# A change to a kernel

A Trainium2 kernel in raw Bass. Each change is traced through the code before it is run; then its result is given, and at the end why.

## The inputs

From the reference program:

~~~python
D_MODEL = 2048
BATCH = 1
SEQ = 256
DEPTH = 1
N_MIXERS = 4
GROUP_WIDTH = D_MODEL // N_MIXERS
GDN_HEADS = 4
GDN_HEAD_DIM = GROUP_WIDTH // GDN_HEADS
MLSTM_HEADS = 4
MLSTM_HEAD_DIM = GROUP_WIDTH // MLSTM_HEADS
RGLRU_BLOCKS = 4
RGLRU_BLOCK_DIM = GROUP_WIDTH // RGLRU_BLOCKS
RGLRU_C = 8.0
RWKV_HEAD_DIM = 64
RWKV_HEADS = GROUP_WIDTH // RWKV_HEAD_DIM
RWKV_DECAY_LORA = 64
RWKV_A_LORA = 64
RWKV_GATE_LORA = 128
CONV_WIDTH = 4
CHUNK = 64
FFN_HIDDEN = -(-8 * D_MODEL // (3 * 256)) * 256
NORM_EPS = 1e-6
RWKV_LN_EPS = 64e-5
GDN_COLS = 4 * GROUP_WIDTH + 2 * GDN_HEADS
MLSTM_COLS = 4 * GROUP_WIDTH + 2 * MLSTM_HEADS
RGLRU_COLS = 2 * GROUP_WIDTH
RWKV_COLS = 3 * GROUP_WIDTH + RWKV_DECAY_LORA + RWKV_A_LORA + RWKV_GATE_LORA
IN_COLS = GDN_COLS + MLSTM_COLS + RGLRU_COLS + RWKV_COLS
MIXER_SPLITS = [GDN_COLS, GDN_COLS + MLSTM_COLS, GDN_COLS + MLSTM_COLS + RGLRU_COLS]
_first_inputs = first_inputs
_narrow_inputs = first_inputs
MEM_LEN = 256
def setup_inputs(seed=0):
    out = dict(first_inputs(seed))
    for name, value in second_inputs(seed + 1).items():
        if name != "x":
            out[name + "_2"] = value
    return out
def setup_inputs(seed=0):
    import zlib
    import numpy as np
    out = dict(_drawn_inputs(seed))
    spreads = {}
    factors = {'mem_2': 8.0,
     'norm_in_g_2': 8.0,
     'norm_mem_g_2': 8.0,
     'w_in_2': 8.0,
     'w_mem_kv_2': 8.0,
     'w_proj_a_2': 8.0,
     'w_proj_b_2': 8.0,
     'w_proj_m_2': 8.0,
     'w_out_2': 8.0}
    for name, (base, spread) in spreads.items():
        noise = np.random.default_rng([zlib.crc32(name.encode()), seed]).standard_normal(out[name].shape)
        drawn = base * np.exp(spread * noise) if base else spread * noise
        out[name] = __import__('jax').numpy.asarray(drawn.astype(out[name].dtype))
    for name, factor in factors.items():
        out[name] = (out[name] * factor).astype(out[name].dtype)
    return out
~~~

## The kernel

This version passes the check below. Parts that the changes do not touch are left out, as marked.

~~~python
from collections import namedtuple
from contextlib import ExitStack
from functools import partial
import numpy as np
import concourse.bass as bass
from concourse import mybir
ALU = mybir.AluOpType
# ... lines 8 to 13 stand in the diff
T = 256
FFN = 5632
NG = FFN // 512
NRAW = 3
NSPL = 4
LEAD = 4
LATE = {256: 2, 512: 1}
LAM = float(np.exp(-0.5))
C_ID, C_ONE, C_BD, C_SI, C_SS, C_BSS, C_BSI, C_M1, C_M1T = range(9)
C_LV = 9
NCM = C_LV + 6
C_TRI, C_UP, C_TRI4, C_MOD4, C_TRI16, C_MOD16 = range(6)
def constants():
# ... lines 27 to 49 left out
    half = 64
    inv = (np.float32(10000.0) ** (-np.arange(half, dtype=np.float32) / np.float32(half))).astype(np.float32)
    ang = np.arange(T, dtype=np.float32)[:, None] * inv[None, :]
# ... lines 53 to 61 left out
def layouts(I):
    def by_dim(a):
        return np.ascontiguousarray(a.T.reshape(16, 128, T).transpose(1, 0, 2))
    tab, at = np.zeros((128, 3 * 128), np.float32), [0, 0]
    for it in PARAMS:
        if it is None:
            at = [at[0] + 1, 0]
            continue
# ... lines 70 to 83 left out
    def tick(self, *name):
        self.n += 1
        if name:
            assert self.value.setdefault(name, self.n) == self.n, name
        return self.sem, 1
    def at(self, *name):
        return self.sem, self.value[name]
    def now(self):
        return self.sem, self.n
class Guess(Mark):
    def at(self, *name):
        return self.sem, self.value.get(name, 1)
# ... lines 96 to 101 left out
        before = self.order[self.n - n] if self.n >= n else None
# ... lines 103 to 105 left out
    def of(self, *name):
        return self.tiles[self.place[name]]
    def free(self, mark, *name):
        self.empty[name] = mark
# ... lines 110 to 116 left out
class Lane:
# ... lines 118 to 121 left out
        for _ in range(n):
# ... lines 123 to 135 left out
    def stage(self, name):
        n, halts = 0, self.counts.setdefault(name, [])
# ... lines 138 to 156 left out
        for _ in self.stage(name):
# ... lines 158 to 175 left out
        for n, _ in enumerate(self.stage(name)):
# ... lines 177 to 190 left out
    for _ in L.stage("rglru"):
# ... lines 192 to 198 left out
    for _ in split:
# ... lines 200 to 202 left out
        for n, _ in enumerate(L.stage(f"mix{m}")):
# ... lines 204 to 209 left out
    for _ in L.stage("mem"):
# ... lines 211 to 243 left out
    for _ in L.stage("xf"):
# ... lines 245 to 263 left out
def program(nc, I, out):
    ctx = ExitStack()
    with ctx:
# ... lines 267 to 284 left out
        AR = sb("AR", [128, NAR])
# ... lines 286 to 288 left out
        def v3(o, a, b):
            return AR[:, o:o + a * b].rearrange("p (a b) -> p a b", a=a)
        def bc(ap, n):
            return ap.unsqueeze(1).broadcast_to([128, n, ap.shape[-1]])
        def mask(k):
            return cm[:, 128 * k:128 * (k + 1)]
        def half(c):
            return slice(64 * c, 64 * c + 64)
        def wide(tile, c):
# ... lines 298 to 303 left out
        def every(ap, b, odd):
            return ap.rearrange("p n (j o b) -> p n j o b", o=2, b=b)[:, :, :, odd, :]
        def packed(bank, c, b):
            return bank[half(c), 0:256].rearrange("p (n j b) -> p n j b", n=8, b=b)
        def packed4(bank, b):
            return bank[:, 0:128].rearrange("p (n j b) -> p n j b", n=4, b=b)
# ... lines 310 to 341 left out
        RU = MVo + 1024
        RW_ = 1 + T
        SC = (RU + 14 * RW_ + 7) // 8 * 8
# ... lines 345 to 375 left out
        cb = v3(SC + 9728 + 2 * T, 8, 64)
        B_ID, B_SS, B_M1T, B_LV = range(4)
# ... lines 378 to 389 left out
        pcol, at = {}, [0, 0]
# ... lines 391 to 494 left out
        def tensor(e, S, ring, lane):
# ... lines 496 to 498 left out
            rw_p, rw_a, rw_v, ml_p, ml_a, ml_v = (S[n] for n in ("rw_p", "rw_a", "rw_v", "ml_p", "ml_a", "ml_v"))
            gd_p, gd_a, gd_v, rg_p, rg_a, rg_v = (S[n] for n in ("gd_p", "gd_a", "gd_v", "rg_p", "rg_a", "rg_v"))
# ... lines 501 to 650 left out
            def square(L):
# ... lines 652 to 655 left out
                for tt in range(2):
                    t = m1(b[:, ts(tt)], rm[:, tt:tt + 1].broadcast_to([128, 128]), ident, tt == 0)
# ... lines 658 to 663 left out
            def bcast(mk, name, o):
                for h in range(0, 4, 2):
                    b = take(*name, h)
                    for j in range(2):
                        for tt in range(2):
                            t = e.transpose(b[:, 256 * j + 128 * tt:256 * j + 128 * tt + 128],
                                            gcol[:, tt, o + h + j:o + h + j + 1].broadcast_to([128, 128]), ident)
                    t.then_inc(*mk.tick(*name, h))
            def invert(mp, mv, ma, key, of, GT, X, XTr, T1, levels, pace):
                def eight(name, lhs, rhs, b):
                    banks = [take(*key, *name, c) for c in range(2)]
                    for n in range(8):
                        for c in range(2):
                            o = banks[c][half(c), 64 * n:64 * n + 64] if b is None else packed(banks[c], c, b)[:, n, :, :]
                            t = m1(o, lhs[c][:, n, :], rhs[c][:, n, :] if b is None else rhs[c][:, n, :, :], n == 0)
                            if n == 7:
                                t.then_inc(*mp.tick(*key, *name, c))
                G_, X_, XT_, T_ = ([of(tile, c) for c in range(2)] for tile in (GT, X, XTr, T1))
                yield pace
                for lv in range(levels):
                    b = 2 << lv
                    for c in range(2):
                        e.wait_ge(*mv.at(*key, "x", lv - 1, c))
# ... lines 687 to 693 stand in the diff
                    yield pace
            def invert_heads(mp, mv, ma, key, GT, X, XTr, T1, levels, pace):
                G_, X_, XT_, T_ = tiles_of(GT, X, XTr, T1)
                order = [(k, par, c) for k in range(4) for par in range(2) for c in range(2)]
                def done(t, k, par, c, *name):
                    if k == 3 and par:
                        t.then_inc(*mp.tick(*key, *name, c))
                yield pace
                for lv in range(levels):
                    b = 2 << lv
                    for c in range(2):
                        e.wait_ge(*mv.at(*key, "x", lv - 1, c))
                    banks = [take(*key, "m1", lv, r) for r in range(2)]
                    for k, par, c in order:
                        t = m1(banks[c ^ par][half(c), 64 * k:64 * k + 64], G_(k, par, c), X_(k, par, c), k == 0)
# ... lines 709 to 715 stand in the diff
                        if step == "m2":
                            t = m1(packed4(banks[c], b)[half(c ^ par), k, :, :], XT_(k, par, c),
                                   every(T_(k, par, c).unsqueeze(1), b, 0)[:, 0, :, :], k == 0)
                        else:
                            t = m1(packed(banks[c], c, b)[:, 4 * par + k, :, :], T_(k, par, c),
                                   every(XT_(k, par, c).unsqueeze(1), b, 1)[:, 0, :, :], k == 0 and par == 0)
                        done(t, k, par, c, step, lv)
                    yield pace
            def join(mp, mv, key, GT, X, XTr, T1, pace):
# ... lines 725 to 727 left out
                for n in range(8):
                    t = m1(b[z, 64 * n:64 * n + 64], GT[a, n, z], X[a, n, a], n == 0)
                t.then_inc(*mp.tick(*key, "m1", "j"))
                yield pace
                b = take(*key, "m3", "j")
                e.wait_ge(*mv.at(*key, "t1", "j"))
                for n in range(8):
                    t = m1(b[a, 64 * n:64 * n + 64], T1[z, n, a], XTr[z, n, z], n == 0)
                t.then_inc(*mp.tick(*key, "m3", "j"))
                yield pace
            def sums(mp, ma, key, tiles, heads=1):
                b = take(*key, "s")
                ind = ones[:, 0:1] if heads == 1 else mask(C_BD)[:, 0:128:64]
                for k, tile in enumerate(tiles):
                    if k % 2 == 0:
                        e.wait_ge(*ma.at(*key, k))
# ... lines 744 to 747 left out
                t.then_inc(*mp.tick(*key, "s"))
            def spread(mp, mv, key, n, col, heads=1):
                e.wait_ge(*mv.at(*key, "r"))
                for k in range(0, n, 2):
                    b = take(*key, "b", k)
                    for j in range(2):
                        for tt in range(2):
                            o = heads * (2 * (k + j) + tt)
                            if heads == 1:
                                t = e.transpose(b[:, 256 * j + 128 * tt:256 * j + 128 * tt + 128], col[:, o:o + 1].broadcast_to([128, 128]),
                                                ident)
                                continue
                            for h in range(heads):
                                q = slice(128 // heads * h, 128 // heads * (h + 1))
                                t = m1(b[q, 256 * j + 128 * tt:256 * j + 128 * tt + 128],
                                       col[:, o + h:o + h + 1].broadcast_to([128, 128 // heads]), ident, j == 0 and tt == 0)
                    t.then_inc(*mp.tick(*key, "b", k))
            def rwkv(L):
                bd = mask(C_BD)
# ... lines 767 to 771 left out
                e.wait_ge(*rw_a.at("sig"))
# ... lines 773 to 778 left out
                for hh in range(2):
# ... lines 780 to 809 left out
                    GT, NT, X, XR, T1 = (v3(SC + 512 * k, 8, 64) for k in (11, 12, 13, 15, 17))
# ... lines 811 to 842 left out
                    e.wait_ge(*rw_a.at(hh, "tok", 2))
# ... lines 844 to 856 left out
                    for c in range(4):
# ... lines 858 to 872 left out
                        else:
                            e.wait_ge(*rw_a.at(hh, "NV", 1))
                            e.wait_ge(*rw_v.at(hh, "inv", "xt", 4, 1))
# ... lines 876 to 883 left out
                        e.wait_ge(*rw_a.at(hh, "Z", c))
# ... lines 885 to 894 left out
                    e.wait_ge(*rw_a.at(hh, "Z", 3))
# ... lines 896 to 914 left out
                    e.wait_ge(*rw_a.at(hh, "Y", 1))
# ... lines 916 to 921 left out
            def mlstm(L):
# ... lines 923 to 931 left out
                for h in range(4):
# ... lines 933 to 948 left out
                    if h == 0:
                        L.upto("m2")
                        e.wait_ge(*drain_a.at("m2"))
# ... lines 952 to 964 left out
            def gdn(L):
# ... lines 966 to 978 left out
                e.wait_ge(*gd_a.at("cv", 2, 3))
# ... lines 980 to 991 left out
                for w, rh in enumerate((K, Q)):
                    for g in range(2):
# ... lines 994 to 997 left out
                        t.then_inc(*gd_p.tick("ga", w, g))
# ... lines 999 to 1004 left out
                for ch in range(2):
                    if ch:
# ... lines 1007 to 1010 left out
                        t.then_inc(*gd_p.tick("KS"))
# ... lines 1012 to 1014 left out
                    e.wait_ge(*gd_v.at("inv", "xt", "j"))
                    for h in range(4):
                        t = m1(b[:, ts(h)], XR8[:, 2 * h + ch, :], R[:, h, :], h == 0)
                    t.then_inc(*gd_p.tick("vn", ch))
                    yield 4.5
                    if ch == 0:
                        b = take("gd", "S")
                        e.wait_ge(*gd_a.at("vn", 0))
                        for h in range(4):
                            t = m1(b[:, ts(h)], Kt[:, h, :], VN[0][:, h, :], h == 0)
                        t.then_inc(*gd_p.tick("S"))
                        yield 4.5
                e.wait_ge(*gd_a.at("vn", 1))
                e.wait_ge(*pool.at("Qd"))
                for g in range(2):
# ... lines 1030 to 1036 left out
                    t.then_inc(*gd_p.tick("O", g))
# ... lines 1038 to 1047 left out
            def rglru(L):
                yield
                wv = w2s[:, :].rearrange("p (n j) -> p n j", n=4)
                X = v3(RU + 1040, 2, T)
# ... lines 1052 to 1171 left out
        def scalar(e, S, ring, lane):
# ... lines 1173 to 1175 left out
            rw_p, rw_a, rw_v, ml_p, ml_a, ml_v = (S[n] for n in ("rw_p", "rw_a", "rw_v", "ml_p", "ml_a", "ml_v"))
            gd_p, gd_a, gd_v, rg_p, rg_a, rg_v = (S[n] for n in ("gd_p", "gd_a", "gd_v", "rg_p", "rg_a", "rg_v"))
# ... lines 1178 to 1190 left out
            def drain(B):
# ... lines 1192 to 1230 left out
                for b in range(2):
# ... lines 1232 to 1249 left out
                    act(dst, src, f, scale=row[:, b:b + 1] if row is not None else 1.0).then_inc(
# ... lines 1251 to 1293 left out
            def to_hi(key, src, landed, ma, gain, put, held):
                for n in range(8):
                    held(n)
                    for j in range(2):
# ... lines 1298 to 1300 left out
                        act(put(k), src[:, k, :], ACT.Copy, scale=gain(k)).then_inc(*ma.tick("hi", k))
# ... lines 1302 to 1305 left out
            def root(mv, ma, r):
                e.wait_ge(*mv.at("ms"))
                act(r, r, ACT.Sqrt).then_inc(*ma.tick("rt"))
            def norm(L):
# ... lines 1310 to 1314 left out
                act(small[:, 126:127], small[:, 127:128], ACT.Copy).then_inc(*nx_a.tick())
                e.copy(gateS[:, 0:2048], small[:, 127:128].broadcast_to([128, 2048])).then_inc(*gt_a.tick("z"))
                e.wait_ge(s_an, 16)
                yield from to_hi("nx", x_dim, {c.start: s for c, s in zip(x_parts, s_x)}, nx_a, lambda k: pc("attn_norm", k), lambda k: nS[:, k, 0, :], lambda n: None)
# ... lines 1319 to 1327 left out
            def scan(L):
# ... lines 1329 to 1341 left out
                act(gc, gc, ACT.Exp, scale=-1.0).then_inc(*gt_a.tick())
# ... lines 1343 to 1353 left out
            def mem(L):
# ... lines 1355 to 1361 left out
                yield from to_hi("me", mem_dim, {0: s_mt}, me_a, lambda k: pc("norm_mem_g_2", k),
# ... lines 1363 to 1368 left out
                    o = (116, 112)[n // 2] + n % 2
                    act(memk, memk, ACT.Square, accum_out=small[:, o:o + 1]).then_inc(*me_a.tick("ss", n))
                yield
                root(me_v, me_a, rm)
                yield
            def lam(L):
                Eq, lam = small[:, 44:48], prm[:, pcol["rglru_lambda"]:pcol["rglru_lambda"] + 4]
                act(Eq, lam, ACT.Abs).then_inc(*rg_a.tick())
# ... lines 1377 to 1384 stand in the diff
                act(dst, dst, ACT.Sqrt).then_inc(*ma.tick(*name, "root"))
            def rwkv(L):
                L.upto("w3")
                for _ in range(2):
                    yield
                e.wait_ge(*rw_v.at("sh", 12))
                act(wU[0:64, 12, 1:], wU[0:64, 12, 1:], ACT.Tanh).then_inc(*rw_a.tick("th"))
                e.wait_ge(*rw_v.at("sh", 13))
                act(wU[:, 13, 1:], wU[:, 13, 1:], ACT.Sigmoid).then_inc(*rw_a.tick("sig"))
# ... lines 1394 to 1396 left out
                for m in range(0, 4, 2):
                    e.wait_ge(*rw_p.at("g2", m))
                    e.copy(yw[:, m:m + 2, :], ps3(ring.of("rw", "g2", m), 2)).then_inc(*rw_a.tick("g2", m))
                    ring.free(rw_a.now(), "rw", "g2", m)
                yield
                for hh in range(2):
# ... lines 1403 to 1408 left out
                    act(u3(7), kk, ACT.Square).then_inc(*rw_a.tick(hh, "kk", 0))
                    for q in range(2):
# ... lines 1411 to 1415 left out
                        t.then_inc(*rw_a.tick(hh, "lo", q))
                        ring.free(rw_a.now(), "rw", hh, "lora", q)
                    yield
                    e.wait_ge(*rw_v.at(hh, "c"))
                    act(W_, c_, ACT.Exp, scale=-LAM).then_inc(*rw_a.tick(hh, "W"))
                    act(Wi, c_, ACT.Exp, scale=LAM).then_inc(*rw_a.tick(hh, "Wi"))
                    e.wait_ge(*rw_v.at(hh, "wp0"))
                    act(Wp, Wp, ACT.Exp, scale=-LAM).then_inc(*rw_a.tick(hh, "Wp"))
                    tok3 = [v3(SC + 512 * (8 + k), 4, 128) for k in range(3)]
                    def by_token(n):
                        e.wait_ge(*rw_p.at(hh, "tok", n))
                        e.copy(tok3[n], ps3(ring.of(hh, "tok", n), 4)).then_inc(*rw_a.tick(hh, "tok", n))
                        ring.free(rw_a.now(), hh, "tok", n)
                    by_token(0)
                    square_roots(rw_v, rw_a, (hh, "kk"), col_rw)
                    yield
                    yield
                    by_token(1)
                    by_token(2)
                    for _ in range(4):
                        yield
                    for c in range(2):
                        e.wait_ge(*rw_p.at(hh, "NV", c))
                        e.copy(v2(SC + 512 * 6, 512)[half(c), :], ring.of("rw", hh, "NV", c)[half(c), :]).then_inc(
# ... lines 1440 to 1446 stand in the diff
                        if c:
                            yield
                        e.wait_ge(*rw_p.at(hh, "Z", c))
                        e.copy(Z.rearrange("p (a m t) e -> p a m t e", a=2, m=2)[p, :, :, c // 2, :],
                               ring.of("rw", hh, "Z", c)[p, 0:256].rearrange("p (a m e) -> p a m e", a=2, m=2)).then_inc(
                            *rw_a.tick(hh, "Z", c))
                        ring.free(rw_a.now(), "rw", hh, "Z", c)
# ... lines 1454 to 1456 left out
                    for par in range(2):
                        q = half(par)
                        e.wait_ge(*rw_p.at(hh, "Y", par))
                        e.copy(Y[q, :, :], ring.of("rw", hh, "Y", par)[q, :].rearrange("p (m t) -> p m t", m=2)).then_inc(
                            *rw_a.tick(hh, "Y", par))
                        ring.free(rw_a.now(), "rw", hh, "Y", par)
                    yield
                    e.wait_ge(*rw_v.at(hh, "mu"))
                    act(u3(0), u3(15), ACT.Square).then_inc(*rw_a.tick(hh, "var", 0))
                    yield
                    square_roots(rw_v, rw_a, (hh, "var"), col_rw)
                    yield
                    yield
            def conv(L, tag, src, n, pname, k0, dst, ma, mv, name, silu=True, per=2):
                for k in range(n):
                    act(dst[:, k, :], src[:, k, 0:T], *((ACT.Copy,) if silu else (ACT.Identity, pc("rglru_conv_b", k0 + k))),
                        scale=pc(pname, k0 + k)).then_inc(*ma.tick(*name, "tap", k))
                for k in range(n):
                    if silu:
                        e.wait_ge(*mv.at(*name, k))
                        act(dst[:, k, :], dst[:, k, :], ACT.Silu).then_inc(*ma.tick(*name, k))
                    if k % per == per - 1:
                        yield
            def head_norm(name, pairs, col, ma, mv):
                for k, (src, tmp) in enumerate(pairs):
                    act(tmp, src, ACT.Square).then_inc(*ma.tick(*name, 2 * k))
                square_roots(mv, ma, name, col)
            def mlstm(L):
# ... lines 1485 to 1487 left out
                for q in range(2):
# ... lines 1489 to 1493 left out
                    yield from conv(L, f"m{q}", mU[:, 4 * q:4 * q + 4, :], 4, "mlstm_conv", 4 * q, (Q, K)[q], ml_a, ml_v, ("cv", q), per=1)
# ... lines 1495 to 1499 left out
                for h in range(4):
# ... lines 1501 to 1509 left out
                    act(S_, S_, ACT.Exp, scale=-1.0).then_inc(*ml_a.tick("S", h))
                    yield
                    if h == 0:
                        L.upto("m2")
# ... lines 1514 to 1518 left out
            def gdn(L):
# ... lines 1520 to 1523 left out
                for q in range(3):
                    L.upto(f"g{q}")
                    e.wait_ge(*pool.at(f"g{q}"))
                    yield from conv(L, f"g{q}", gU[:, 4 * q:4 * q + 4, :], 4, "gdn_conv", 4 * q, cd[:, 4 * q:4 * q + 4, :],
                                    gd_a, gd_v, ("cv", q))
                    if q < 2:
                        e.wait_ge(*gd_a.at("cv", q, 3))
                        for k in (0, 2):
                            act(u4(4 + 2 * q)[:, k:k + 2, :], cd[:, 4 * q + k:4 * q + k + 2, :], ACT.Square).then_inc(
                                *gd_a.tick("qk", 4 * q + k))
                square_roots(gd_v, gd_a, ("qk",), col_gd)
# ... lines 1535 to 1537 left out
                for dst, name in ((Vt[:, 0:4, :], ("vt", 0)), (Vt[:, 4:8, :], ("vt", 1)), (Kt, ("kt",))):
                    e.wait_ge(*gd_p.at(*name))
                    e.copy(dst, ps3(ring.of(*name), 4)).then_inc(*gd_a.tick(*name))
                    ring.free(gd_a.now(), *name)
# ... lines 1542 to 1544 left out
                for dst, name in ((Gb, "gb"), (Bb, "bb")):
                    for h in range(0, 4, 2):
                        e.wait_ge(*gd_p.at(name, h))
                        e.copy(dst[:, h:h + 2, :], ps3(ring.of(name, h), 2)).then_inc(*gd_a.tick(name, h))
                        ring.free(gd_a.now(), name, h)
                e.wait_ge(*gd_v.at("dt0"))
                act(DT, DT, ACT.Exp).then_inc(*gd_a.tick("D"))
# ... lines 1552 to 1554 left out
                act(kd, kd, ACT.Exp).then_inc(*gd_a.tick("kd"))
                act(eG, gcol[:, 1, 0:4], ACT.Exp).then_inc(*gd_a.tick("eG"))
                act(Gb[:, :, 128:256], Gb[:, :, 128:256], ACT.Exp).then_inc(*gd_a.tick("Gb"))
                for _ in range(3):
                    yield
                Kt = v3(SC + 1024 * 9, 4, 128)
                e.wait_ge(*gd_a.at("kd"))
                for h in range(4):
                    t = act(Kt[:, h, :], Kt[:, h, :], ACT.Copy, scale=kd[:, h:h + 1])
# ... lines 1564 to 1570 stand in the diff
                    ring.free(gd_a.now(), "gd", "vn", ch)
                    yield
                    if ch == 0:
                        yield
                        yield
                yield
                L.upto("g3")
                e.wait_ge(*gd_v.at("O", 1))
                head_norm(("gdnrm",), [(u4(2)[:, k:k + 2, :], v3(SC + 5120, 4, T)[:, k:k + 2, :]) for k in (0, 2)], col_rw, gd_a, gd_v)
                e.wait_ge(*pool.at("g3"))
                act(mix[:, 0:4, :], mix[:, 0:4, :], ACT.Silu).then_inc(*gd_a.tick("z"))
                yield
                yield
            def gelu(L):
# ... lines 1585 to 1590 left out
                act(GA, GA, ACT.Tanh, scale=0.044715 * float(np.sqrt(2.0 / np.pi))).then_inc(*rg_a.tick("th"))
                yield
            def rglru(L):
# ... lines 1594 to 1596 left out
                X, Rr, Ii, Aa, Th = (v3(RU + 1040 + 512 * k, 2, T) for k in range(5))
                for hf in range(2):
# ... lines 1599 to 1604 left out
                    yield from conv(L, "r0", rU[:, s2, :], 2, "rglru_conv", 2 * hf, X, rg_a, rg_v, ("cv", hf), False, 1)
# ... lines 1606 to 1615 left out
                    for j in range(2):
                        t = act(Th[:, j, :], Rr[:, j, :], ACT.Tanh, scale=Lp[:, 2 * hf + j:2 * hf + j + 1])
                    for j in range(2):
                        t = act(Aa[:, j, :], Rr[:, j, :], ACT.Exp, scale=Ln[:, 2 * hf + j:2 * hf + j + 1])
# ... lines 1620 to 1638 left out
            def split1(q):
                def go(L):
                    for k in range(4 * q, 4 * q + 4):
                        e.wait_ge(*tr_p.at("x1", k))
                        act(xS[:, k, 0, :], ring.of("x1", k)[:, 0:T], ACT.Copy, scale=pc("ffn_norm", k)).then_inc(
# ... lines 1644 to 1647 left out
            def split2(q):
                def go(L):
                    e.wait_ge(*st_v.at("gg"))
                    for k in range(4 * q, 4 * q + 4):
                        e.wait_ge(*tr_p.at("x2", k))
                        act(nS[:, k, 0, :], ring.of("x2", k)[:, 0:T], ACT.Copy, scale=gg[:, k:k + 1]).then_inc(*sp_a.tick("x2", k))
# ... lines 1654 to 1711 left out
            def final(L):
                act(small[:, 126:127], small[:, 127:128], ACT.Sqrt).then_inc(*fn_a.tick())
                for tt in range(2):
# ... lines 1715 to 1719 left out
                    act(o, o, ACT.Copy, scale=r4[:, tt:tt + 1]).then_inc(*fn_a.tick("ot", tt))
# ... lines 1721 to 1731 left out
        def vector(e, S, ring, lane):
# ... lines 1733 to 1735 left out
            rw_p, rw_a, rw_v, ml_p, ml_a, ml_v = (S[n] for n in ("rw_p", "rw_a", "rw_v", "ml_p", "ml_a", "ml_v"))
            gd_p, gd_a, gd_v, rg_p, rg_a, rg_v = (S[n] for n in ("gd_p", "gd_a", "gd_v", "rg_p", "rg_a", "rg_v"))
# ... lines 1738 to 1741 left out
            def own(mk):
                e.wait_ge(*mk.now())
            def low_first(n):
                name, c = ((0,) if n == 2 else ("first", n)), w_parts[n]
                e.wait_ge(*hi.at(*name))
                tt2(ringL[:, 0, c], raw[:, 0, c], ringH[:, 0, c].bitcast(F32), SUB).then_inc(*lo.tick(*name))
            def low(h):
# ... lines 1749 to 1751 left out
                tt2(ringL[:, h % NSPL, o], raw[:, u % NRAW, h0 * cols:(h0 + nh) * cols], ringH[:, h % NSPL, o].bitcast(F32),
                    SUB).then_inc(*lo.tick(h))
# ... lines 1754 to 1818 left out
            def rope(tag, tt, ps):
# ... lines 1820 to 1828 left out
                tt2(t_, x, cos_.unsqueeze(1).unsqueeze(1).broadcast_to([128, 4, 2, 64]), MUL).then_inc(*drain_v.tick())
                stt(out=r_[:, :, 0, :], in0=x[:, :, 1, :], scalar=-1.0, in1=bc(sin_, 4), op0=MUL, op1=MUL).then_inc(*drain_v.tick())
                tt2(r_[:, :, 1, :], x[:, :, 0, :], bc(sin_, 4), MUL).then_inc(*drain_v.tick(*name))
                own(drain_v)
                tt2(ropeT[:, tt, :], ropeT[:, tt, :], ropeR[:, tt, :], ADD).then_inc(*drain_v.tick("rope", tag, tt))
            def unit(i):
# ... lines 1835 to 1845 left out
                if s.pos == 4 and s.block.n and kind[blocks[s.block.n - 1].tag] == "fu":
                    g = int(blocks[s.block.n - 1].tag[2:])
                    for b in range(2):
                        d = 4 * (g % 2) + 2 * b
                        e.wait_ge(*drain_a.at("h", g, b))
                        tt2(hS[:, d:d + 2, 1, :], ps3(ring.of("h", g, b), 2), hS[:, d:d + 2, 0, :].bitcast(F32), SUB).then_inc(
                            *drain_v.tick("h", g, b))
                        ring.free(drain_v.now(), "h", g, b)
            def to_lo(key, src, ma, mv, gain, put):
                for n in range(8):
                    for j in range(2):
                        k = 2 * n + j
                        e.wait_ge(*ma.at("hi", k))
                        oh, ol = put(k)
                        stt(out=ol, in0=src[:, k, :], scalar=gain(k), in1=oh.bitcast(F32), op0=MUL,
                            op1=SUB).then_inc(*mv.tick("lo", k))
# ... lines 1862 to 1869 left out
            def norm(L):
                e.wait_ge(*pool.at("small"))
                e.tensor_copy(gateS[:, 2048:4096], small[:, 127:128].broadcast_to([128, 2048])).then_inc(*gt_v.tick("z"))
# ... lines 1873 to 1878 left out
                tt2(gL, wsm.rearrange("p k (g h) -> p k g h", g=4), gH.bitcast(F32), SUB).then_inc(*gt_v.tick("gl"))
# ... lines 1880 to 1885 left out
            def scan(L):
# ... lines 1887 to 1926 left out
                tt2(e_[0:4, :], b[0:4, 0:T], m_[0:4, :], SUB).then_inc(*gt_v.tick("e"))
# ... lines 1928 to 1937 left out
                stt(out=m_[0:4, :], in0=m_[0:4, :], scalar=-1.0, in1=zr[0:4, :], op0=MUL, op1=SUB).then_inc(*gt_v.tick())
# ... lines 1939 to 1971 left out
            def mem(L):
                e.wait_ge(s_p, 16)
                yield from to_lo("me", mem_dim, me_a, me_v, lambda k: pc("norm_mem_g_2", k),
# ... lines 1975 to 1991 left out
            def pairs(key, mv, of, GT, XTr, groups=(0, 1)):
                first = [(s, bc(mask(C_M1T), 4), bc(ident, 4)) for s in (slice(4 * g, 4 * g + 4) for g in groups)]
                for s, pairs, one in first:
                    tt2(XTr[:, s, :], GT[:, s, :], pairs, MUL).then_inc(*mv.tick())
                for s, pairs, one in first:
                    own(mv)
                    tt2(XTr[:, s, :], one, XTr[:, s, :], SUB).then_inc(*mv.tick())
            def invert(key, mp, mv, of, X, XTr, T1, levels):
                own(mv)
                for c in range(2):
                    e.transpose(of(X, c), of(XTr, c)).then_inc(*mv.tick(*key, "x", -1, c))
                yield
                for lv in range(levels):
# ... lines 2005 to 2051 stand in the diff
                        ring.free(mv.now(), *key, "m1", lv, r)
                    yield
                    if lv < levels - 1:
# ... lines 2055 to 2064 stand in the diff
                        x = every(narrow(XTr, c), b, 1)
                        e.wait_ge(*mp.at(*key, "m3", lv, c))
                        tt2(x, x, packed(ring.of(*key, "m3", lv, c), c, b), SUB).then_inc(*mv.tick(*key, "xt", lv, c))
                        ring.free(mv.now(), *key, "m3", lv, c)
                    yield
            def join(key, mp, mv, XTr, T1):
                a, z = half(0), half(1)
                e.wait_ge(*mp.at(*key, "m1", "j"))
                e.tensor_copy(T1[z, :, a], ring.of(*key, "m1", "j")[z, :].rearrange("p (n j) -> p n j", n=8)).then_inc(
                    *mv.tick(*key, "t1", "j"))
                ring.free(mv.now(), *key, "m1", "j")
                yield
                e.wait_ge(*mp.at(*key, "m3", "j"))
                tsc(XTr[a, :, z], ring.of(*key, "m3", "j")[a, :].rearrange("p (n j) -> p n j", n=8), -1.0, None, MUL).then_inc(
                    *mv.tick(*key, "xt", "j"))
                ring.free(mv.now(), *key, "m3", "j")
                yield
            def one_over_root(mp, ma, mv, key, col, scale, eps):
                w = col.shape[-1]
                e.wait_ge(*mp.at(*key, "s"))
                tsc(col, ring.of(*key, "s")[:, 0:w], scale, eps, MUL, ADD).then_inc(*mv.tick(*key, "sums"))
                ring.free(mv.now(), *key, "s")
                e.wait_ge(*ma.at(*key, "root"))
                e.reciprocal(col, col).then_inc(*mv.tick(*key, "r"))
            def rwkv(L):
# ... lines 2090 to 2092 left out
                for k, m, n in ((B_ID, C_ID, 1), (B_SS, C_BSS, 1), (B_M1T, C_M1T, 1), (B_LV, C_LV, 5)):
                    both = cm[:, 128 * m:128 * (m + n)].rearrange("p (k c) -> p k c", c=128)
                    t = tt2(cb[:, k:k + n, :], both[:, :, 0:64], both[:, :, 64:128], ADD)
                t.then_inc(*rw_v.tick())
                e.wait_ge(s_mh[2], 16)
                def shift(k, to):
                    e.wait_ge(*pool.at(f"w{k // 4 + 4 * (k % 4 == 2)}"))
                    tt2(to, wU[:, k:k + 2, 0:T], wU[:, k:k + 2, 1:], SUB).then_inc(*rw_v.tick())
# ... lines 2101 to 2109 left out
                for hh in range(2):
# ... lines 2111 to 2120 left out
                    e.wait_ge(*rw_a.at(hh, "lo", 0))
# ... lines 2122 to 2125 left out
                    tt2(Wp, c_, sg, SUB).then_inc(*rw_v.tick(hh, "wp0"))
                    yield
                    e.wait_ge(*rw_a.at(hh, "lo", 1))
# ... lines 2129 to 2139 left out
                    one_over_root(rw_p, rw_a, rw_v, (hh, "kk"), col_rw, 1.0, 1e-6)
# ... lines 2141 to 2146 left out
                    e.wait_ge(*rw_a.at(hh, "Wp"))
# ... lines 2148 to 2166 left out
                    GT, NT, X, XR, T1 = (v3(SC + 512 * k, 8, 64) for k in (11, 12, 13, 15, 17))
                    RBv = v3(SC + 512 * 11, 4, 128), v3(SC + 512 * 12, 4, 128)
                    RK = v3(SC + 512 * 0, 4, 128), v3(SC + 512 * 1, 4, 128)
                    def product(name, dsts, msk, sgn):
                        for par in range(2):
                            e.wait_ge(*rw_p.at(hh, name, par))
                            stt(out=dsts[par], in0=ps3(ring.of("rw", hh, name, par), 4), scalar=sgn, in1=bc(mask(msk), 4),
                                op0=MUL, op1=MUL).then_inc(*rw_v.tick(hh, name, par))
                            ring.free(rw_v.now(), "rw", hh, name, par)
                    def within(name, dst, sgn):
                        for par in range(2):
                            e.wait_ge(*rw_p.at(hh, name, par))
                            ps = ring.of("rw", hh, name, par)[:, 0:256].rearrange("p (n j) -> p n j", n=4)
                            stt(out=dst[:, 4 * par:4 * par + 4, :], in0=ps, scalar=sgn, in1=bc(cb[:, B_SS, :], 4), op0=MUL,
                                op1=MUL).then_inc(*rw_v.tick(hh, name, par))
                            ring.free(rw_v.now(), "rw", hh, name, par)
                    if hh == 0:
                        e.wait_ge(*me_v.at("lo", 15))
                    within("G", GT, -1.0)
# ... lines 2186 to 2196 stand in the diff
                    product("RB", RBv, C_BSI, 1.0)
                    rhs = v3(SC + 512 * 13, 8, 64)
                    Sc = [v3(SC + 512 * 17 + 128 * k, 2, 64) for k in range(4)]
                    tmpS = v3(SC + 512 * 18, 2, 64)
                    for c in range(4):
                        tt, p0 = c // 2, 64 * (c % 2)
                        p = slice(p0, p0 + 64)
                        nvv, rv = (y.rearrange("p (a m t) e -> p a m t e", a=2, m=2)[p, :, :, tt, :] for y in (NV, rhs))
# ... lines 2205 to 2216 left out
                        wcv = wc[:, :, c:c + 1].broadcast_to([128, 2, 64])
# ... lines 2218 to 2239 left out
                    one_over_root(rw_p, rw_a, rw_v, (hh, "var"), col_rw, 1.0 / 64, 64e-5)
# ... lines 2241 to 2254 left out
            def conv(src, n, pname, stride, k0, dst, ma, mv, name, per=2):
                for k in range(n):
                    e.wait_ge(*ma.at(*name, "tap", k))
# ... lines 2258 to 2266 left out
            def mlstm(L):
                Q, K = mix[:, 0:4, :], mix[:, 8:12, :]
                e.wait_ge(*pool.at("mU"))
                for q in range(2):
# ... lines 2271 to 2274 left out
                    yield from conv(mU[:, 4 * q:4 * q + 4, :], 4, "mlstm_conv", 8, 4 * q, (Q, K)[q], ml_a, ml_v, ("cv", q), 1)
# ... lines 2276 to 2280 left out
                for h in range(4):
# ... lines 2282 to 2289 left out
                    tt2(S_[:, 256:384], S_[:, 256:384], mask(C_SI), MUL).then_inc(*ml_v.tick())
# ... lines 2291 to 2335 left out
            def gdn(L):
# ... lines 2337 to 2347 left out
                e.wait_ge(*gd_a.at("cv", 2, 3))
                for k in range(0, 8, 2):
                    b = ring.of("qk", "b", k)
                    e.wait_ge(*gd_p.at("qk", "b", k))
# ... lines 2352 to 2361 left out
                e.wait_ge(*gd_a.at("gb", 2))
# ... lines 2363 to 2368 left out
                e.wait_ge(*gd_a.at("D"))
                tt2(D8, D8, bc(mask(C_SI), 8), MUL).then_inc(*gd_v.tick("D"))
                kd, eG = small[:, 32:36], small[:, 36:40]
                tt2(kd, Gb[:, :, 127], gcol[:, 0, 0:4], SUB).then_inc(*gd_v.tick("kd0"))
# ... lines 2373 to 2376 left out
                for w, dst in enumerate((G8, A8)):
                    for g in range(2):
                        s = slice(4 * g, 4 * g + 4)
                        e.wait_ge(*gd_p.at("ga", w, g))
# ... lines 2381 to 2402 left out
                for ch in range(2):
                    if ch:
                        e.wait_ge(*gd_p.at("KS"))
# ... lines 2406 to 2411 left out
                        tt2(R, Vt4[:, :, 1, :], R, SUB).then_inc(*gd_v.tick())
# ... lines 2413 to 2416 left out
                    if ch == 0:
                        e.wait_ge(*gd_p.at("S"))
# ... lines 2419 to 2422 left out
                for g in range(2):
                    e.wait_ge(*gd_p.at("O", g))
# ... lines 2425 to 2430 left out
                for k in range(4):
                    if k % 2 == 0:
                        e.wait_ge(*gd_p.at("gdnrm", "b", k))
# ... lines 2434 to 2438 left out
                e.wait_ge(*gd_a.at("z"))
# ... lines 2440 to 2450 left out
            def rglru(L):
                e.memset(rU[:, :, 0:3], 0.0).then_inc(*rg_v.tick("pad"))
                yield
                X, Rr, Ii, Aa, Th = (v3(RU + 1040 + 512 * k, 2, T) for k in range(5))
# ... lines 2455 to 2480 left out
            def split(name, dst, src, ks):
                def go(L):
                    for k in ks:
                        e.wait_ge(*sp_a.at(name, k))
                        tt2(dst[:, k, 1, :], src(k), dst[:, k, 0, :].bitcast(F32), SUB).then_inc(*sp_v.tick(name, k))
# ... lines 2486 to 2516 left out
            def scaled_split(name, dst, pname, ks):
                def go(L):
                    for k in ks:
                        e.wait_ge(*sp_a.at(name, k))
                        stt(out=dst[:, k, 1, :], in0=ring.of(name, k)[:, 0:T], scalar=pc(pname, k) if pname else gg[:, k:k + 1],
                            in1=dst[:, k, 0, :].bitcast(F32), op0=MUL, op1=SUB).then_inc(*sp_v.tick(name, k))
# ... lines 2523 to 2526 left out
            def pair_split(name, dst, k0, k1):
                def go(L):
                    for k in range(k0, k1, 2):
                        e.wait_ge(*sp_a.at(name, k))
                        tt2(dst[:, k:k + 2, 1, :], ps3(ring.of(name, k), 2), dst[:, k:k + 2, 0, :].bitcast(F32), SUB).then_inc(
# ... lines 2532 to 2606 left out
        def gpsimd(e, S, ring, lane):
            use, drain_a, drain_v, pool, nx_a, me_a = (S[n] for n in ("use", "drain_a", "drain_v", "pool", "nx_a", "me_a"))
            nx_p, rw_p, me_v, nx_v, gd_p, gd_a, gd_v, rg_a, rg_v, ml_v, sp_v, at_v = (
# ... lines 2610 to 2612 left out
            def unit(i):
# ... lines 2614 to 2620 left out
                if s.last and tag[0] == "w":
# ... lines 2622 to 2625 left out
                    e.tensor_tensor(wU[:, k:k + 2, 1:], wU[:, k:k + 2, 1:], bc(rxb, 2), MUL).then_inc(*pool.tick(tag))
                if s.last and tag.strip(".") in scaled:
# ... lines 2628 to 2630 left out
                    e.tensor_tensor(rows, rows, bc(rmb if kind[tag] == "kv" else rxb, rows.shape[1]), MUL).then_inc(*pool.tick(tag))
# ... lines 2632 to 2662 left out
            def gdn(L):
# ... lines 2664 to 2672 left out
                e.wait_ge(*gd_a.at("bb", 2))
                e.tensor_tensor(DB, DB, bc(mask(C_SS), 8), MUL).then_inc(*pool.tick())
# ... lines 2675 to 2679 left out
                e.wait_ge(*gd_a.at("Gb"))
                e.wait_ge(*gd_p.at("ga", 1, 1))
                e.tensor_tensor(Q, Q, Gb[:, :, 128:256], MUL).then_inc(*pool.tick("Qd"))
                yield
            def rglru(L):
                X, Rr, Ii, Aa, Th = (v3(RU + 1040 + 512 * k, 2, T) for k in range(5))
                yield
                L.upto("r0")
                for hf in range(2):
# ... lines 2689 to 2692 left out
                    e.tensor_tensor(Ii, Ii, X, MUL).then_inc(*pool.tick("ix", hf))
# ... lines 2694 to 2697 left out
            def gains(L):
                e.wait_ge(*gd_v.at("end"))
                e.dma_start(gfb, I["final_norm"].rearrange("(a n) -> a n", a=1).broadcast_to([128, D])).then_inc(s_gf, 16)
# ... lines 2701 to 2730 left out
            def xc(L):
# ... lines 2732 to 2735 left out
                e.dma_start(gnb, I["norm_final_g_2"].rearrange("(a n) -> a n", a=1).broadcast_to([128, D])).then_inc(s_gn, 16)
# ... lines 2737 to 2846 left out
        ring = Ring(PS[4:8])
# ... lines 2848 to 2892 left out
~~~

## The check

Each version is built for the chip and then run in the instruction-level simulator with its race detector on. The run must end, and the outputs must be finite and agree with the reference within bounds. A version can fail by a data race, a semaphore race, a deadlock, NaN or inf, wrong values, a read of memory that it has not written, or a refusal by the build. The simulator fills memory that was never written with NaN and refuses most reads of bytes that still belong to an earlier tile.

## Change 1, to the kernel above

~~~diff
--- before.py
+++ after.py
@@ -8,6 +8,7 @@
 ACT = mybir.ActivationFunctionType
 F32 = mybir.dt.float32
 F32R = mybir.dt.float32r
+I32 = mybir.dt.int32
 AX_X = mybir.AxisListType.X
 MUL, ADD, SUB, MAX, MIN, BYP = ALU.mult, ALU.add, ALU.subtract, ALU.max, ALU.min, ALU.bypass
 D = 2048
@@ -687,7 +688,9 @@
                     eight(("m1", lv), G_, X_, None)
                     yield pace
                     for c in range(2):
-                        e.wait_ge(*mv.at(*key, "t1", lv, c))
+                        e.wait_ge(*(ma if lv < levels - 1 else mv).at(*key, "t1", lv, c))
+                        if lv:
+                            e.wait_ge(*mv.at(*key, "xt", lv - 1, c))
                     eight(("m2", lv), XT_, [every(T_[c], b, 0) for c in range(2)], b)
                     if lv == levels - 1:
                         eight(("m3", lv), T_, [every(XT_[c], b, 1) for c in range(2)], b)
@@ -709,7 +712,8 @@
                         done(t, k, par, c ^ par, "m1", lv)
                     yield pace
                     for r in range(2):
-                        e.wait_ge(*mv.at(*key, "t1", lv, r))
+                        e.wait_ge(*(ma if lv < levels - 1 else mv).at(*key, "t1", lv, r))
+                        e.wait_ge(*mv.at(*key, "xt", lv - 1, r))
                     step = "m2" if lv < levels - 1 else "m3"
                     banks = [take(*key, step, lv, c) for c in range(2)]
                     for k, par, c in order:
@@ -1377,8 +1381,27 @@
                 e.wait_ge(*rg_a.now())
                 act(Eq, Eq, ACT.Exp, scale=-1.0).then_inc(*rg_a.tick("E"))
                 yield
-            def others(halts):
-                for _ in range(halts):
+            def invert(key, mp, ma, of, T1, levels):
+                yield
+                for lv in range(levels):
+                    for c in range(2 if lv < levels - 1 else 0):
+                        e.wait_ge(*mp.at(*key, "m1", lv, c))
+                        act(of(T1, c), ring.of(*key, "m1", lv, c)[half(c), :].rearrange("p (n j) -> p n j", n=8), ACT.Copy,
+                            scale=-1.0).then_inc(*ma.tick(*key, "t1", lv, c))
+                        ring.free(ma.now(), *key, "m1", lv, c)
+                    yield
+                    yield
+                yield
+                yield
+            def invert_heads(key, mp, ma, T1, levels):
+                yield
+                for lv in range(levels):
+                    for r in range(2 if lv < levels - 1 else 0):
+                        e.wait_ge(*mp.at(*key, "m1", lv, r))
+                        act(T1[:, 4 * r:4 * r + 4, :], ring.of(*key, "m1", lv, r)[:, 0:256].rearrange("p (n j) -> p n j", n=4),
+                            ACT.Copy, scale=-1.0).then_inc(*ma.tick(*key, "t1", lv, r))
+                        ring.free(ma.now(), *key, "m1", lv, r)
+                    yield
                     yield
             def square_roots(mv, ma, name, dst):
                 e.wait_ge(*mv.at(*name, "sums"))
@@ -1440,7 +1463,7 @@
                             *rw_a.tick(hh, "NV", c))
                         ring.free(rw_a.now(), "rw", hh, "NV", c)
                     yield
-                    yield from others(11)
+                    yield from invert_heads((hh, "inv"), rw_p, rw_a, v3(SC + 512 * 17, 8, 64), 5)
                     Z, Y = v3(SC + 512 * 14, 8, 64), u3(15)
                     for c in range(4):
                         p = half(c % 2)
@@ -1564,7 +1587,7 @@
                 t.then_inc(*gd_a.tick("kdt"))
                 for _ in range(2):
                     yield
-                yield from others(13)
+                yield from invert(("inv",), gd_p, gd_a, wide, v3(SC + 1024 * 6, 8, 128), 5)
                 for ch in range(2):
                     e.wait_ge(*gd_p.at("vn", ch))
                     e.copy(v3(SC + 1024 * 6 + 512 * ch, 4, 128), ps3(ring.of("gd", "vn", ch), 4)).then_inc(*gd_a.tick("vn", ch))
@@ -2005,47 +2028,54 @@
                     b = 2 << lv
                     for c in range(2):
                         m = mask(C_LV + lv)[half(c), half(c)].unsqueeze(1).broadcast_to([64, 8, 64])
+                        if lv < levels - 1:
+                            continue
                         e.wait_ge(*mp.at(*key, "m1", lv, c))
                         tt2(of(T1, c), ring.of(*key, "m1", lv, c)[half(c), :].rearrange("p (n j) -> p n j", n=8), m, MUL).then_inc(
                             *mv.tick(*key, "t1", lv, c))
                         ring.free(mv.now(), *key, "m1", lv, c)
                     yield
                     for c in range(2):
-                        x = every(of(X, c), b, 0)
+                        x, ps = every(of(X, c), b, 0), packed(ring.of(*key, "m2", lv, c), c, b)
                         e.wait_ge(*mp.at(*key, "m2", lv, c))
-                        tt2(x, x, packed(ring.of(*key, "m2", lv, c), c, b), SUB).then_inc(*mv.tick(*key, "x", lv, c))
+                        if lv < levels - 1:
+                            m = mask(C_LV + lv)[half(c), half(c)].unsqueeze(1).broadcast_to([64, 8, 64])
+                            t = e.copy_predicated(x, every(m, b, 0).bitcast(I32), ps)
+                        else:
+                            t = tt2(x, x, ps, SUB)
+                        t.then_inc(*mv.tick(*key, "x", lv, c))
                         ring.free(mv.now(), *key, "m2", lv, c)
                     for c in range(2):
                         if lv < levels - 1:
                             e.wait_ge(*mv.at(*key, "x", lv, c))
-                            e.transpose(of(XTr, c), of(X, c)).then_inc(*mv.tick())
+                            e.transpose(of(XTr, c), of(X, c)).then_inc(*mv.tick(*key, "xt", lv, c))
                             continue
                         x = every(of(XTr, c), b, 1)
                         e.wait_ge(*mp.at(*key, "m3", lv, c))
                         tt2(x, x, packed(ring.of(*key, "m3", lv, c), c, b), SUB).then_inc(*mv.tick(*key, "xt", lv, c))
                         ring.free(mv.now(), *key, "m3", lv, c)
                     yield
-            def turn_heads(mv, X, XTr, pars=(0, 1)):
+            def turn_heads(key, lv, mv, X, XTr, pars=(0, 1)):
                 for c in range(2):
                     for par in pars:
-                        e.transpose(XTr[half(c), 4 * par:4 * par + 4, :], X[half(c ^ par), 4 * c:4 * c + 4, :]).then_inc(*mv.tick())
-            def pairs_of_heads(key, mv, GT, X, XTr):
+                        e.transpose(XTr[half(c), 4 * par:4 * par + 4, :], X[half(c ^ par), 4 * c:4 * c + 4, :]).then_inc(
+                            *mv.tick(*((*key, "xt", lv, c) if par else ())))
+            def pairs_of_heads(mv, GT, XTr):
                 tt2(XTr[:, :, :], GT[:, :, :], bc(cb[:, B_M1T, :], 8), MUL).then_inc(*mv.tick())
                 own(mv)
                 tt2(XTr[:, :, :], bc(cb[:, B_ID, :], 8), XTr[:, :, :], SUB).then_inc(*mv.tick())
+            def first_of_heads(key, mv, X, XTr):
                 own(mv)
                 for par in range(2):
                     for c in range(2):
                         h = half(c ^ par)
                         e.transpose(X[h, 4 * c:4 * c + 4, :], XTr[h, 4 * par:4 * par + 4, :]).then_inc(
                             *mv.tick(*((*key, "x", -1, c) if par else ())))
-                own(mv)
-                turn_heads(mv, X, XTr, (1,))
             def invert_heads(key, mp, mv, X, XTr, T1, levels):
                 yield
                 for lv in range(levels):
                     b = 2 << lv
-                    for r in range(2):
+                    for r in range(2 if lv == levels - 1 else 0):
                         e.wait_ge(*mp.at(*key, "m1", lv, r))
                         tt2(T1[:, 4 * r:4 * r + 4, :], ring.of(*key, "m1", lv, r)[:, 0:256].rearrange("p (n j) -> p n j", n=4),
                             bc(cb[:, B_LV + lv, :], 4), MUL).then_inc(*mv.tick(*key, "t1", lv, r))
@@ -2055,10 +2085,11 @@
                         for c in range(2):
                             x = every(X[:, 4 * c:4 * c + 4, :], b, 0)
                             e.wait_ge(*mp.at(*key, "m2", lv, c))
-                            tt2(x, x, packed4(ring.of(*key, "m2", lv, c), b), SUB).then_inc(*mv.tick(*key, "x", lv, c))
+                            e.copy_predicated(x, every(bc(cb[:, B_LV + lv, :], 4), b, 0).bitcast(I32),
+                                              packed4(ring.of(*key, "m2", lv, c), b)).then_inc(*mv.tick(*key, "x", lv, c))
                             ring.free(mv.now(), *key, "m2", lv, c)
                         own(mv)
-                        turn_heads(mv, X, XTr)
+                        turn_heads(key, lv, mv, X, XTr)
                         yield
                         continue
                     for c in range(2):
@@ -2186,11 +2217,14 @@
                     own(rw_v)
                     yield
                     within("N", NT, 1.0)
-                    pairs_of_heads((hh, "inv"), rw_v, GT, X, XR)
+                    pairs_of_heads(rw_v, GT, XR)
                     yield
                     product("RK", RK, C_BSI, 1.0)
+                    first_of_heads((hh, "inv"), rw_v, X, XR)
                     yield
                     NV = v3(SC + 512 * 6, 8, 64)
+                    own(rw_v)
+                    turn_heads((hh, "inv"), -1, rw_v, X, XR, (1,))
                     yield
                     own(rw_v)
                     yield from invert_heads((hh, "inv"), rw_p, rw_v, X, XR, T1, 5)
~~~

### Trace

1. Hunks in order.
   - `I32` is added.
   - Tensor `invert` and `invert_heads`: m2/m3 now wait on `ma` "t1" for levels 0..3 and on `mv` "t1" at level 4, plus a wait on `mv` "xt", lv-1.
   - Scalar: `others` becomes `invert` and `invert_heads`, which evacuate the m1 banks to T1 with scale -1 and free them. Two call sites change.
   - Vector `invert`: T1 only at level 4, `copy_predicated` into X at levels 0..3, and the transposes into XTr get named ticks.
   - Vector `turn_heads`, `pairs_of_heads`, `first_of_heads`: named "xt" ticks, with the first transposes split into later stages.
   - Vector `invert_heads`: the same change as `invert`, with `cb` masks.
   - Vector `rwkv`: `first_of_heads` moves after product "RK", and `turn_heads(..., -1, ...)` follows a yield and `own(rw_v)`.

2. Algebra of the unmasked T1. Before, T1 = M∘(G X) and X -= X T1 on even column blocks. Now T1 = -(G X), and the product -(X G X) is copied only where the mask is nonzero. At level lv, X is block diagonal with blocks b = 2<<lv. The (odd, even) block of X G X is therefore X_oo (G X)_oe, the same value the masked form gave. The old X at those positions is 0, since X starts as the transpose of I - M1T∘GT and only earlier levels add entries. Overwriting with the negated product equals the subtraction.
   - Level 0: b=2, j=16. Level 3: b=16, j=2. `every(m, b, 0)`, `x` and `packed(...)` all have shape [64, 8, j, b], which is 256 elements.
   - In the head form, [128, 4, j, b] is 128 elements, matching `bank[:, 0:128]`.

3. Level 4 sign. Scalar runs `range(2 if lv < levels - 1 else 0)`, so nothing at level 4. Vector writes a positive masked T1 and keeps `tt2(x, x, ps, SUB)` and the m3 subtraction. The old sign convention is intact on both paths. The `continue` in gdn skips c=0 and c=1 for levels 0..3, and the head form uses `range(2 if lv == levels - 1 else 0)`. Each T1 has exactly one writer per level, and each m1 bank is freed once.

4. Can the predicate be true at a zero? The mask is fp32 1.0 or 0.0, reinterpreted as int32: 0x3f800000 or 0. In `cb` it is a sum of the two column halves. The C_LV masks belong to 64-wide diagonal blocks, so one summand is 0 and the result is again 0 or 1. The lines of `constants()` are left out, but the old code multiplied by these same masks.

5. Operand legality of `copy_predicated`. The mask is in SBUF, the data in PSUM and the output in SBUF. There is one PSUM input and one SBUF input, so neither the one-PSUM-input limit nor the two-SBUF-quadrant rule in the Trainium skill's VectorE page is touched. Mask and output start on the same partition. The three free dims match what `tt2` used here. The Trainium skill does not give a dimension limit for this instruction, so some build risk remains. Scalar reads PSUM and writes SBUF with `ACT.Copy` and a float scale, a form used elsewhere in this kernel.

6. Is XTr ready for m2? Formerly the T1 wait on vector covered the preceding transposes, and T1 is now on another engine. The added wait is `mv.at(*key, "xt", lv - 1, ...)`.
   - gdn level 0 has no such wait, but XTr was written before `own(mv)` and the "x", -1 transposes, on which m1 waited.
   - gdn levels 1..4 find "xt" 0..3 ticked by `mv.tick(*key, "xt", lv, c)`.
   - rwkv level 0 needs ("xt", -1, r). `turn_heads(key, -1, ..., (1,))` ticks it for c=0 and c=1 because par is 1.
   - Later rwkv levels issue par 0 and then par 1 with only par 1 named. The count includes the par 0 tick, so the wait covers both.

7. T1 write after read. Scalar's T1 at level 1 waits for m1 level 1. That matmul follows m2 level 0 on TensorE, where the Trainium skill's TensorE page says matmuls start and complete in program order. It also waited on "x", 0, which itself waited on m2. Vector's level 4 T1 waits on m1 level 4, issued after m2 level 3, which waited on scalar's level 3 T1. The write-after-write pair is ordered.

8. First T1 write against older users of those bytes. rwkv T1 is SC+512*17 on scalar and in vector's and tensor's tuples. Scalar waits on m1 level 0, and tensor waited on "x", -1, which comes after all earlier vector work on that region, including `Sc` of hh=0. The `rwkv` stage's own vector work after "x", -1 and before T1 is only `turn_heads`, in regions 13 and 15. For gdn, scalar names SC+1024*6, 8 by 128. Vector's argument stands in left-out lines. Scalar's vn copies reuse that address only after tensor's join.

9. XTr rewrite against m2 reading it. Both "m2" waits, c=0 and c=1, precede the transposes in vector order. `own(mv)` or the "x" waits hold the transposes until X is complete. The next `copy_predicated` on X waits for m2 of level lv+1, and tensor had waited on "xt", lv, so the transposes' reads of X are finished.

10. Moved `first_of_heads`. `pairs_of_heads` ends with a write of XR, and `own(mv)` opens `first_of_heads`, so its read is ordered. `turn_heads` overwrites XR's par 1 half, and `own(rw_v)` before it waits for the transposes that read it. X is written later than before. Its first printed reader is m1 level 0, which waits on "x", -1. Product RK writes regions 0 and 1, disjoint from 13 and 15.

11. Deadlock question: do the stage counts hold? Scalar `invert_heads` yields 1 + 5*2 = 11, replacing 11. Scalar `invert` yields 1 + 10 + 2 = 13, replacing 13. Vector's `invert_heads` also gives 11, and its `invert` plus `join` give 11 + 2. In rwkv vector the number of yields before the inversion is unchanged. Scalar's T1 sits in the same stage as tensor's m1, where vector's was, so m2 in the next stage finds it. Banks are freed under the same ring names, with marks from `ma.now()` right after the tick.

12. Does `ma` on tensor match rw_a and gd_a? The calls are left out. The parameter already stands in both signatures, and the ticks come from `rw_a` and `gd_a` with keys `(hh, "inv")` and `("inv",)`, which fit the existing waits.

13. Weighing. No printed line shows an unordered access, a missing tick or a wrong sign. The riskiest new access is m2's read of XTr while T1 comes from another engine. It is closed by `e.wait_ge(*mv.at(*key, "xt", lv - 1, r))` together with `turn_heads` at level -1. The residual risk is a builder rule for `copy_predicated` with a broadcast, reinterpreted mask. The forecast is that the version should pass.

Verdict before the run: it passes the check (chance of passing: 84 in 100).

### Result

The version passed the check. It also gave the right result on a Trainium2 chip.

## Why change 1 passed

A near version failed with a data race:

~~~text
RaceCondition: Single-core race (core 0)
READ(AR) without proper synchronization with prior op WRITE(AR) which is DVE instruction #178, but this READ is only synchronized with DVE instructions through #171.
Prior Instruction I-17319 : DVE StreamTranspose wait:S[s_rw_v]>=42 out=[dt.float32@AR_set+21840:[[25904, 64], [1, 256]]] in=[dt.float32@AR_set+1678416:[[25904, 64], [1, 256]]]  update:S[s_rw_v]++1
Current Instruction I-879 :  PE Matmult out=[dt.float32@ps5_set+32768:[[512, 64], [1, 32]]] in=[dt.float32@AR_set+22864:[[25904, 64], [4, 16], [1, 2]], dt.float32@AR_set+21840:[[25904, 64], [1, 64]]] start_tensor_calc=True stop_tensor_calc=True tile_size=(64, 64) tile_position=(0, 64) 
~~~

From that version to this one (the hunks that bear on the fault; 2 others are left out):

~~~diff
--- before.py
+++ after.py
@@ -712,4 +714,5 @@
                     for r in range(2):
                         e.wait_ge(*(ma if lv < levels - 1 else mv).at(*key, "t1", lv, r))
+                        e.wait_ge(*mv.at(*key, "xt", lv - 1, r))
                     step = "m2" if lv < levels - 1 else "m3"
                     banks = [take(*key, step, lv, c) for c in range(2)]
@@ -2053,8 +2056,9 @@
                         ring.free(mv.now(), *key, "m3", lv, c)
                     yield
-            def turn_heads(mv, X, XTr, pars=(0, 1)):
+            def turn_heads(key, lv, mv, X, XTr, pars=(0, 1)):
                 for c in range(2):
                     for par in pars:
-                        e.transpose(XTr[half(c), 4 * par:4 * par + 4, :], X[half(c ^ par), 4 * c:4 * c + 4, :]).then_inc(*mv.tick())
+                        e.transpose(XTr[half(c), 4 * par:4 * par + 4, :], X[half(c ^ par), 4 * c:4 * c + 4, :]).then_inc(
+                            *mv.tick(*((*key, "xt", lv, c) if par else ())))
             def pairs_of_heads(mv, GT, XTr):
                 tt2(XTr[:, :, :], GT[:, :, :], bc(cb[:, B_M1T, :], 8), MUL).then_inc(*mv.tick())
@@ -2086,5 +2090,5 @@
                             ring.free(mv.now(), *key, "m2", lv, c)
                         own(mv)
-                        turn_heads(mv, X, XTr)
+                        turn_heads(key, lv, mv, X, XTr)
                         yield
                         continue
@@ -2221,5 +2225,5 @@
                     NV = v3(SC + 512 * 6, 8, 64)
                     own(rw_v)
-                    turn_heads(rw_v, X, XR, (1,))
+                    turn_heads((hh, "inv"), -1, rw_v, X, XR, (1,))
                     yield
                     own(rw_v)
~~~

The weakest place is level 0 of the head form. T1 used to come from VectorE, so the wait on `mv` "t1" also covered the earlier transposes into XTr, which count on the same semaphore. T1 now comes from ScalarE, which waits only for m1. Of the inversion's ticks, that matmul waits only for "x", -1, ticked before `turn_heads` rewrites the par 1 half of XR.

The near version lacked the "xt" wait. Its message names a DVE StreamTranspose writing AR+21840 and a PE Matmult reading AR+21840 with AR+22864. The matmul's `[4, 16], [1, 2]` pattern is `every(..., b, 0)` with b = 2, hence m2 at level 0. The operands lie 1024 elements apart, as regions 15 and 17 do. The transpose's input, less 64 rows of 25904, starts at 20560. With X two regions below XR, XR starts at 21584, so 21840 is its par 1 half. The transpose is therefore the c = 0 one of the level -1 call.

Here `e.wait_ge(*mv.at(*key, "xt", lv - 1, r))` waits for the tick that `turn_heads((hh, "inv"), -1, rw_v, X, XR, (1,))` now names. The rule is that a cross-engine read needs a wait reaching its writer. The message and the programming model both give it.

The trace in hindsight. The forecast was right. Step 6 decided it: it saw that the old T1 wait had covered the transposes, and found both level -1 ticks because par is 1. Step 13 named this same access as the riskiest. One clause of step 10 is false, without harm: X is also read by `turn_heads` at level -1, which comes before any m1 wait and is ordered by `own(rw_v)`, so m1 level 0 is not its only early reader. The recounts of 256 and 128 elements and of 11 and 13 yields hold. The result settles step 5's doubt about `copy_predicated` with a broadcast, reinterpreted mask: the build took it, and the simulator and the chip run gave right values. Step 4's mask contents and step 12's `ma` arguments rested on left-out lines, as did step 8's gdn part. The trace named no second fault.

To carry over. When a producer moves to another engine, list what else the old wait on its semaphore covered, here the transposes into XTr. Check that the consumer now waits for each by a named tick, the one before the first loop level included.
